# A change to a kernel

A Trainium2 kernel in raw Bass. Each change is traced through the code before it is run; then its result is given, and at the end why.

## The inputs

From the reference program:

~~~python
D_MODEL = 1024
BATCH = 1
SEQ = 256
DEPTH = 1
RMS_EPS = 1e-6
N_MIX_GROUPS = 4
GROUP_W = D_MODEL // N_MIX_GROUPS
D_MIX = N_MIX_GROUPS * GROUP_W
HGRN_HEADS = 4
HGRN_DK = GROUP_W // HGRN_HEADS
HGRN_DV = GROUP_W // HGRN_HEADS
HGRN_CHUNK = 64
S5_CH = 16
S5_GROUPS = GROUP_W // S5_CH
S5_STATE = 64
S5_DT_MIN = 1e-3
S5_DT_MAX = 1e-1
RWKV_HS = 64
RWKV_HEADS = GROUP_W // RWKV_HS
RWKV_W_LORA = 64
RWKV_A_LORA = 64
RWKV_V_LORA = 32
RWKV_G_LORA = 128
RWKV_GN_EPS = 64e-5
RWKV_SIZES = (GROUP_W, GROUP_W, GROUP_W, RWKV_W_LORA, RWKV_A_LORA, RWKV_G_LORA)
RWKV_COLS = 3 * GROUP_W + RWKV_W_LORA + RWKV_A_LORA + RWKV_G_LORA
LRU_HEADS = 4
LRU_HD = GROUP_W // LRU_HEADS
LRU_CONV = 4
LRU_C = 8.0
MOE_GROUPS = 4
MOE_PER_GROUP = 8
N_EXPERTS = MOE_GROUPS * MOE_PER_GROUP
MOE_TOPK = 2
D_EXPERT = 512
COL_SIZES = (GROUP_W, GROUP_W, GROUP_W, GROUP_W, GROUP_W, RWKV_COLS, GROUP_W, GROUP_W)
D_IN = 7 * GROUP_W + RWKV_COLS
~~~

The reference program's inputs, by name, type and shape:

~~~text
x: float32 [1, 256, 1024]
norm1_w: float32 [1, 1024]
w_in: float32 [1, 1024, 2816]
hgrn_lb_logits: float32 [1, 256]
hgrn_norm_w: float32 [1, 256]
s5_lambda_re: float32 [1, 16, 64]
s5_lambda_im: float32 [1, 16, 64]
s5_log_dt: float32 [1, 16]
s5_b_re: float32 [1, 16, 64, 16]
s5_b_im: float32 [1, 16, 64, 16]
s5_c_re: float32 [1, 16, 16, 64]
s5_c_im: float32 [1, 16, 16, 64]
s5_d: float32 [1, 256]
s5_w_glu: float32 [1, 256, 512]
rwkv_mu: float32 [1, 1024]
rwkv_w0: float32 [1, 256]
rwkv_w2: float32 [1, 64, 256]
rwkv_a0: float32 [1, 256]
rwkv_a2: float32 [1, 64, 256]
rwkv_g2: float32 [1, 128, 256]
rwkv_k_k: float32 [1, 256]
rwkv_k_a: float32 [1, 256]
rwkv_r_k: float32 [1, 256]
rwkv_v0: float32 [0, 256]
rwkv_v1: float32 [0, 256, 32]
rwkv_v2: float32 [0, 32, 256]
rwkv_ln_w: float32 [1, 256]
rwkv_ln_b: float32 [1, 256]
lru_conv_w: float32 [1, 4, 256]
lru_conv_b: float32 [1, 256]
lru_wa: float32 [1, 4, 64, 64]
lru_ba: float32 [1, 256]
lru_wx: float32 [1, 4, 64, 64]
lru_bx: float32 [1, 256]
lru_lambda: float32 [1, 256]
merge_gain: float32 [1, 1024]
w_out: float32 [1, 1024, 1024]
norm2_w: float32 [1, 1024]
moe_coarse_w: float32 [1, 1024, 4]
moe_coarse_b: float32 [1, 4]
moe_fine_w: float32 [1, 4, 1024, 8]
moe_fine_b: float32 [1, 4, 8]
moe_w_gate: float32 [1, 32, 1024, 512]
moe_w_up: float32 [1, 32, 1024, 512]
moe_w_down: float32 [1, 32, 512, 1024]
final_norm_w: float32 [1024]
~~~

## The kernel

This version passes the check below. Parts that the changes do not touch are left out, as marked.

~~~python
import math
from contextlib import ExitStack
import concourse.bass as bass
from concourse import mybir
F32 = mybir.dt.float32
I32 = mybir.dt.int32
U32 = mybir.dt.uint32
ALU = mybir.AluOpType
ACT = mybir.ActivationFunctionType
AX = mybir.AxisListType
P = 128
SEQ = 256
D_MODEL = 1024
DC = D_MODEL // P
GROUP_W = 256
NB = GROUP_W // P
TB = SEQ // P
# ... lines 18 to 24 stand in the diff
NCH = SEQ // CH
NM = NB * NCH
RW_C = math.exp(-0.5)
LEVELS = int(math.log2(CH))
HG_LEVELS = (128, 64, 32, 16, 8, 4, 2, 1)
S5_T = 8
# ... lines 31 to 40 left out
TWO_PI = 2 * math.pi
TP1 = 6.28125
TP2 = 0.0019350051879882812
TP3 = TWO_PI - TP1 - TP2
MAGIC = 12582912.0
# ... lines 46 to 60 left out
def build_layer(nc, x, xT, params, small, glu, router, w_in, w_out, norm2_w, final_w, w_gate, w_up, w_down, out, dbg=None):
    with ExitStack() as ctx:
        def sb(name, shape, dt=F32):
            return ctx.enter_context(nc.sbuf_tensor(name, shape, dt))
        def sem(name):
            return ctx.enter_context(nc.semaphore(name))
        ring = sb("ring", [P, UNITS * UNIT])
        spread = sb("spread", [P, 8192])
# ... lines 69 to 73 left out
        lxp = sb("lxp", [P, NB, SEQ + 3])
        kept = {n: sb("kept_" + n, [P, NB, SEQ]) for n in ("hf", "hq", "hi", "su", "lg", "hg")}
        kept["lx"] = lxp
        kept.update(pads)
        ident = sb("ident", [P, P])
        ones = sb("ones", [P, P])
        headsum = sb("headsum", [P, P])
        ident64 = sb("ident64", [P, CH])
        lev = sb("lev", [P, LEVELS, CH])
        m_strict = sb("m_strict", [P, CH])
        m_incl = sb("m_incl", [P, CH])
        xor_i = kept["hg"][:, 0, 0:2 * CH].rearrange("p (a b) -> p a b", a=2).bitcast(I32)
        xor_f = kept["hg"][:, 1, 0:CH]
        cst = sb("cst", [P, 8])
        state = sb("state", [P, 2, NB, CH])
        state_g = sb("state_g", [P, NB, CH])
        rhs_t = sb("rhs_t", [P, NB, CH])
# ... lines 91 to 97 stand in the diff
        iota = kept["hq"][:, 1, 0:SLOTS]
        iota32 = kept["hq"][:, 1, SLOTS:SLOTS + N_EXPERTS]
        rout = kept["hi"][:, :, :].rearrange("p a b -> p (a b)")[:, 0:DC * 36 + 36]
        banks8 = ctx.enter_context(nc.psum_tensor("banks8", [P, 8, 512], F32))
        ps = [banks8[:, i, :] for i in range(8)]
        def w(i, n=1):
            return work[:, i:i + n, :].rearrange("p a b -> p (a b)")
        def w3(i):
            return work[:, i, :].rearrange("p (a b) -> p a b", a=NB)
        def pc(name, j=0):
            a, _ = PCOL[name]
            return par[:, a + j:a + j + 1]
        def pcs(name):
            a, n = PCOL[name]
            return par[:, a:a + n]
        def sc(name):
            a, n = SCOL[name]
            return sml[:, a:a + n]
        def flat(t):
            return t[:, :, :].rearrange("p a b -> p (a b)")
# ... lines 118 to 122 left out
        s_wout = sem("s_wout")
        s_xnat = sem("s_xnat")
# ... lines 125 to 128 left out
        v_own = sem("v_own")
        a_own = sem("a_own")
        g_own = sem("g_own")
        consts = sem("consts")
# ... lines 133 to 139 left out
        proj_kept = sem("proj_kept")
# ... lines 141 to 143 left out
        lora_act = sem("lora_act")
# ... lines 145 to 147 left out
        head_mm = sem("head_mm")
        kk_max = sem("kk_max")
# ... lines 150 to 152 left out
        score_mm = sem("score_mm")
        score_kept = sem("score_kept")
        nat_mm = sem("nat_mm")
        nat_kept = sem("nat_kept")
        lev_m = sem("lev_m")
        lev_p = sem("lev_p")
        lev_pk = sem("lev_pk")
        lev_x = sem("lev_x")
        lev_xk = sem("lev_xk")
        ch_rhs = sem("ch_rhs")
        ch_rhsk = sem("ch_rhsk")
        ch_u = sem("ch_u")
        ch_uk = sem("ch_uk")
        ch_s = sem("ch_s")
        ch_sk = sem("ch_sk")
        ch_y = sem("ch_y")
        y_kept = sem("y_kept")
# ... lines 170 to 175 stand in the diff
        hg_diff = sem("hg_diff")
        hg_e = sem("hg_e")
        hg_scaled = sem("hg_scaled")
# ... lines 179 to 189 left out
        s5_dt = sem("s5_dt")
        s5_th = sem("s5_th")
        s5_trig = sem("s5_trig")
        s5_b = sem("s5_b")
        s5_bt = sem("s5_bt")
        s5_bu = sem("s5_bu")
        s5_rot = sem("s5_rot")
        s5_x = sem("s5_x")
        s5_y = sem("s5_y")
        s5_pre = sem("s5_pre")
        s5_gelu = sem("s5_gelu")
        s5_glu = sem("s5_glu")
        s5_sig = sem("s5_sig")
        lr_sp = sem("lr_sp")
        lr_xc = sem("lr_xc")
        lr_coef = sem("lr_coef")
        lr_mm = sem("lr_mm")
        lr_gates = sem("lr_gates")
        lr_ln = sem("lr_ln")
        lr_sq = sem("lr_sq")
        lr_gelu = sem("lr_gelu")
        mg_sq = sem("mg_sq")
        mg_mm = sem("mg_mm")
        mg_rstd = sem("mg_rstd")
        mixed = sem("mixed")
# ... lines 215 to 254 left out
        cosT = spread[:, 0:2048].rearrange("p (j t) -> p j t", j=S5_T)
        sinT = spread[:, 2048:4096].rearrange("p (j t) -> p j t", j=S5_T)
        s5w = [spread[:, 4096 + 1024 * i:4096 + 1024 * (i + 1)].rearrange("p (j t) -> p j t", j=4) for i in range(4)]
# ... lines 258 to 263 stand in the diff
        def mix_ap(n, b):
            t = mixT[n]
            return t[:, b, 1:SEQ + 1] if n == 2 else t[:, b, :]
        def mix3(n):
            t = mixT[n]
            return t[:, :, 1:SEQ + 1] if n == 2 else t[:, :, :]
# ... lines 270 to 273 left out
        lg = work[:, 12, 0:72].rearrange("p (b n) -> p b n", b=TB)
# ... lines 275 to 299 left out
        def _(sp):
            sp.dma_start(xs[:, :], xT).then_inc(s_x, 16)
            sp.dma_start(par[:, :], params).then_inc(s_x, 16)
            sp.dma_start(win(0), w_in[0]).then_inc(s_win[0], 16)
            sp.dma_start(sml[:, :], small).then_inc(s_small, 16)
            for n in range(1, 11):
                sp.dma_start(win(n), w_in[n]).then_inc(s_win[n], 16)
            def load_unit(u, e, first=False):
                for ab in range(2):
                    src = (wg_d, wg_d, wu_d, wu_d, wd_d, wd_d)[u]
                    sp.dma_start(unit_w(u, ab), src[e + ab, :, (u % 2) * 2048:(u % 2 + 1) * 2048]).then_inc(unit_full[u], 16)
            for u in range(UNITS):
                sp.wait_ge(proj_mm, min(2 * u + 2, 11))
                load_unit(u, 0)
# ... lines 314 to 319 stand in the diff
            sp.dma_start(n2w, norm2_w.partition_broadcast(P)).then_inc(s_rows, 16)
            sp.dma_start(fw, final_w.partition_broadcast(P)).then_inc(s_rows, 16)
            if dbg is not None:
                for n in range(4):
                    sp.dma_start(dbg[n], mix3(n)).then_inc(s_out, 16)
                sp.wait_ge(s_out, 64)
            with sp.Fori(1, PAIRS) as i:
                for u in range(UNITS):
                    sp.wait_ge(unit_free[u], i)
                    load_unit(u, 2 * i)
            sp.wait_ge(routed, 2)
# ... lines 331 to 343 left out
        def _(pool):
            G = nc.gpsimd
            n = [0]
            def link(ins, s=None):
                n[0] += 1
                ins.then_inc(g_own, 1)
                pool.wait_ge(g_own, n[0])
# ... lines 351 to 387 left out
        def _(pe):
# ... lines 389 to 394 left out
            for g in range(11):
# ... lines 396 to 405 left out
                if g == 2:
# ... lines 407 to 413 left out
                    for b in range(NB):
                        i = mm(ps[4][:, b * SEQ:(b + 1) * SEQ], g2[:, b * P:(b + 1) * P], pads["wag"][:, 1, 1:SEQ + 1], start=True, stop=True)
                    i.then_inc(lora_mm, 1)
                    pe.wait_ge(kk_sq, 1)
                    mm(ps[5], headsum[:, :], w(8), start=True, stop=True).then_inc(head_mm, 1)
# ... lines 419 to 426 stand in the diff
                        r = slice(64 * h, 64 * h + 64)
# ... lines 428 to 435 stand in the diff
                if k == 2:
                    pe.wait_ge(score_kept, 1)
                for m in range(NM):
                    for h in range(2):
                        r = slice(64 * h, 64 * h + 64)
                        b, c = m // NCH, m % NCH
                        src = pads["v"][r, b, 1 + c * CH:1 + (c + 1) * CH] if k == 0 else w(1 + k)[r, m * CH:(m + 1) * CH]
                        i = mm(ps[banks[k]][r, m * CH:(m + 1) * CH], src, ident64[r, :], start=True, stop=True)
                i.then_inc(nat_mm, 1)
            for l in range(LEVELS):
                pe.wait_ge(lev_m, l + 1)
                if l >= 1:
                    pe.wait_ge(lev_xk, 2 * l)
                if l == 0:
                    pe.wait_ge(score_kept, 4)
                for m in range(NM):
                    for h in range(2):
# ... lines 453 to 458 stand in the diff
                        for h in range(2):
                            r = slice(64 * h, 64 * h + 64)
                            i = mm(ps[4][r, m * CH:(m + 1) * CH], w(12)[r, m * CH:(m + 1) * CH], w(13)[r, m * CH:(m + 1) * CH], start=True, stop=True)
                    i.then_inc(lev_x, 1)
                for m in range(NM):
                    for h in range(2):
# ... lines 465 to 471 stand in the diff
                    pe.wait_ge(ch_sk, 2 * c)
                for b in range(NB):
                    m = b * NCH + c
# ... lines 475 to 480 left out
                i.then_inc(ch_rhs, 1)
                pe.wait_ge(ch_rhsk, c + 1)
# ... lines 483 to 487 left out
                i.then_inc(ch_u, 1)
                pe.wait_ge(ch_uk, c + 1)
                if c < NCH - 1:
                    for b in range(NB):
                        m = b * NCH + c
                        for h in range(2):
                            r = slice(64 * h, 64 * h + 64)
                            o = ps[5][r, b * CH:(b + 1) * CH]
# ... lines 496 to 565 stand in the diff
                for tb in range(TB):
                    i = pe.transpose(ps[5][:, tb * 256 + b * P:tb * 256 + (b + 1) * P], kept["hi"][:, b, tb * P:(tb + 1) * P], ident[:, :])
            i.then_inc(hg_vt, 1)
            pe.wait_ge(hg_vn, 1)
            for li, L in enumerate(HG_LEVELS):
                pe.wait_ge(hg_scaled, li + 1)
                if li >= 4:
                    pe.wait_ge(hg_sck, li - 3)
# ... lines 574 to 729 left out
        def _(act):
            A = nc.scalar
            n_own = [0]
            def link(ins):
                n_own[0] += 1
                ins.then_inc(a_own, 1)
                act.wait_ge(a_own, n_own[0])
            act.wait_ge(consts, 1)
            act.wait_ge(s_x, 32)
            A.activation(w(0, 2), xs[:, 0:1024], ACT.Square).then_inc(sq_act, 1)
            def inv_sqrt(src, dst, eps_col, scale, ready):
                link(A.activation(dst, src, ACT.Ln, bias=cst[:, eps_col:eps_col + 1], scale=scale))
                A.activation(dst, dst, ACT.Exp, scale=-0.5).then_inc(ready, 1)
            act.wait_ge(ms_mm, 1)
            inv_sqrt(ps[2][:, 0:SEQ], rstd[:, :], 0, 1.0 / D_MODEL, rstd1)
            def keep(g):
                name = GROUPS[g]
                act.wait_ge(proj_mm, g + 1)
                src = ps[g % 2].rearrange("p (b t) -> p b t", b=NB)
# ... lines 749 to 755 stand in the diff
            A.activation(pads["wag"][:, 1, 1:SEQ + 1], pads["wag"][:, 1, 1:SEQ + 1], ACT.Sigmoid).then_inc(wag_act, 1)
            keep(2)
            act.wait_ge(lora_mm, 1)
            for b in range(NB):
                A.activation(w3(9)[:, b, :], ps[2][:, b * SEQ:(b + 1) * SEQ], ACT.Sigmoid, bias=pc("w0", b)).then_inc(lora_act, 1)
            for b in range(NB):
                A.activation(w3(10)[:, b, :], ps[3][:, b * SEQ:(b + 1) * SEQ], ACT.Sigmoid, bias=pc("a0", b)).then_inc(lora_act, 1)
            A.copy(w(15), ps[4]).then_inc(lora_act, 1)
# ... lines 764 to 766 left out
            A.activation(w(12), w(11), ACT.Exp, scale=-RW_C).then_inc(rw_exp, 1)
            A.activation(w(13), w(11), ACT.Exp, scale=RW_C).then_inc(rw_exp, 1)
            act.wait_ge(rw_cum, 2)
            A.activation(w(14), w(9), ACT.Exp, scale=-RW_C).then_inc(rw_exp, 1)
            act.wait_ge(kk_max, 1)
            link(A.activation(w(8), w(8), ACT.Ln, scale=2.0 ** 20))
            A.activation(w(8), w(8), ACT.Exp, scale=-0.5, bias=cst[:, 1:2]).then_inc(kk_inv, 1)
# ... lines 774 to 834 stand in the diff
            A.copy(w(14), ps[5]).then_inc(hg_vn, 1)
            for k, L in enumerate(HG_LEVELS):
                act.wait_ge(hg_diff, k + 1)
                d = w(13).rearrange("p (n two l) -> p n two l", two=2, l=L)
                A.activation(d[:, :, 0, :], d[:, :, 0, :], ACT.Exp, scale=-1.0).then_inc(hg_e, 1)
                A.activation(d[:, :, 1, :], d[:, :, 1, :], ACT.Exp).then_inc(hg_e, 1)
            act.wait_ge(hg_omm, 1)
            link(A.activation(w(0), ps[2], ACT.Ln, bias=cst[:, 0:1], scale=1.0 / HEAD))
            A.activation(w(0), w(0), ACT.Exp, scale=-0.5).then_inc(hg_orstd, 1)
            merge(3)
            for tb in range(TB):
                act.wait_ge(h_ready, 2 * tb + 2)
                A.activation(w(14 + 2 * tb, 2), hN[:, tb, :], ACT.Square, accum_out=col[:, 8 + tb:9 + tb]).then_inc(n2_ss, 1)
# ... lines 848 to 877 left out
            for tb in range(TB):
                act.wait_ge(fin_ss, tb + 1)
                link(A.activation(col[:, 14 + tb:15 + tb], col[:, 12 + tb:13 + tb], ACT.Ln, bias=cst[:, 0:1], scale=1.0 / D_MODEL))
                A.activation(col[:, 14 + tb:15 + tb], col[:, 14 + tb:15 + tb], ACT.Exp, scale=-0.5).then_inc(fin_rstd, 1)
        @block.vector
        def _(dve):
            V = nc.vector
            tt, ts, stt = V.tensor_tensor, V.tensor_scalar, V.scalar_tensor_tensor
            MUL, ADD, SUB = ALU.mult, ALU.add, ALU.subtract
            count = {}
            def link(ins, s=v_own):
                count[id(s)] = count.get(id(s), 0) + 1
                ins.then_inc(s, 1)
                dve.wait_ge(s, count[id(s)])
            dve.wait_ge(s_x, 32)
            link(tt(w(2, 2), xs[:, 1024:2048], xs[:, 1024:2048], MUL), sq_dve)
# ... lines 894 to 899 stand in the diff
                for b in range(NB):
                    ins = stt(t[:, b, 1:SEQ + 1], w3(17)[:, b, :], pc("mu", mu + b), t[:, b, 1:SEQ + 1], MUL, ADD)
                    link(ins, wag_mixed if name == "wag" and b == 1 else v_own)
# ... lines 903 to 908 left out
            dve.wait_ge(proj_kept, 1)
            shift_mix("wag", 6)
            dve.wait_ge(consts, 3)
# ... lines 912 to 946 left out
            def by_chunk(t):
                return t.rearrange("p (m t) -> p m t", m=NM)
            dve.wait_ge(rw_exp, 3)
            link(stt(AR[:, :, 0, :], by_chunk(w(7)), -1.0, by_chunk(w(14)), MUL, MUL))
            for b in range(NB):
                link(tt(AR[:, b * NCH:(b + 1) * NCH, 1, :], r3[:, b, :].rearrange("p (c t) -> p c t", t=CH),
                        w3(12)[:, b, :].rearrange("p (c t) -> p c t", t=CH), MUL))
            link(V.tensor_copy(gend[:, :], by_chunk(w(12))[:, :, CH - 1]))
            link(tt(w(2), w(6), w(13), MUL))
# ... lines 956 to 1050 stand in the diff
                return (hi[:, :, 16:32].unsqueeze(3).broadcast_to([P, S5_T, 16, 16]),
                        lo[:, :, 0:16].unsqueeze(2).broadcast_to([P, S5_T, 16, 16]))
            c4, s4 = (t.rearrange("p j (a b) -> p j a b", a=16) for t in (cosT, sinT))
            tmp = spread[:, 4096:6144].rearrange("p (j a b) -> p j a b", j=S5_T, a=16)
            link(tt(c4, *outer(cs, cs), MUL))
            link(tt(tmp, *outer(sn, sn), MUL))
            link(tt(cosT, cosT, tmp.rearrange("p j a b -> p j (a b)"), SUB))
# ... lines 1058 to 1063 stand in the diff
            link(ts(S[4], S[4], -1.0, None, ADD))
            link(tt(S[5], S[1], sn[:, :, 1], MUL))
            link(tt(S[6], lr, lr, MUL))
# ... lines 1067 to 1078 left out
            dve.wait_ge(consts, 5)
# ... lines 1080 to 1083 left out
            for k, (p1, p2, op) in enumerate((("bre", "bim", SUB), ("bim", "bre", ADD))):
                link(tt(t1, by_tile(p1), S[8].unsqueeze(2).broadcast_to([P, S5_T, 16]), MUL))
                link(tt(t2, by_tile(p2), S[9].unsqueeze(2).broadcast_to([P, S5_T, 16]), MUL))
                dst = bnat[k].rearrange("p (j c) -> p j c", j=S5_T)
# ... lines 1088 to 1129 stand in the diff
            link(ts(w(17), w(0), 1e-18, None, ALU.max), hg_f)
            link(tt(hq, hq, w(13), MUL))
            link(V.tensor_copy(hf, w(1)))
# ... lines 1133 to 1135 left out
            lam = w(17)
# ... lines 1137 to 1155 left out
            for k in range(LEVELS):
                li = k + 2
                dve.wait_ge(hg_sc, li + 1)
                src = banks8[:, 2 * (li % 2):2 * (li % 2) + 2, 0:256].rearrange("p e (n t) -> p e n t", n=4)
# ... lines 1160 to 1171 left out
            link(tt(w(1), ps[6], w(2), ADD))
            link(tt(w(0), w(1), w(1), MUL), hg_osq)
            dve.wait_ge(hg_orstd, 1)
# ... lines 1175 to 1181 stand in the diff
                    dve.wait_ge(wo_mm, 2 * tb + n + 1)
                    part = hN[:, tb, n * 512:(n + 1) * 512]
                    link(tt(part, ps[2 + 2 * tb + n], part, ADD), h_ready)
# ... lines 1185 to 1190 left out
            dve.wait_ge(consts, 6)
# ... lines 1192 to 1357 left out
~~~

## The check

Each version is built for the chip and then run in the instruction-level simulator with its race detector on. The run must end, and the outputs must be finite and agree with the reference within bounds. A version can fail by a data race, a semaphore race, a deadlock, NaN or inf, wrong values, a read of memory that it has not written, or a refusal by the build. The simulator fills memory that was never written with NaN and refuses most reads of bytes that still belong to an earlier tile.

## Change 1, to the kernel above

~~~diff
--- before.py
+++ after.py
@@ -18,7 +18,7 @@
 HEAD = 64
 RMS_EPS = 1e-6
 GN_EPS = 64e-5
-GROUPS = ["wag", "k", "r", "v", "hf", "hq", "hi", "su", "lx", "lg", "hg"]
+GROUPS = ["wag", "k", "r", "v", "su", "lx", "lg", "hf", "hq", "hi", "hg"]
 FIRST_COLUMN = {"hq": 0, "hf": 256, "hi": 512, "hg": 768, "su": 1024, "r": 1280, "k": 1536, "v": 1792,
                 "wag": 2048, "lg": 2304, "lx": 2560}
 CH = 64
@@ -91,7 +91,6 @@
         u_t = sb("u_t", [P, NB, CH])
         gend = sb("gend", [P, NM])
         rstd = sb("rstd", [P, SEQ])
-        rst2 = rstd
         col = sb("col", [P, 64])
         s5c = sb("s5c", [P, 16, S5_T])
         prefix = kept["hq"][:, 0, 0:P]
@@ -170,6 +169,7 @@
         gn_mm = sem("gn_mm")
         gn_sq = sem("gn_sq")
         gn_rstd = sem("gn_rstd")
+        rw_done = sem("rw_done")
         hg_gates = sem("hg_gates")
         hg_f = sem("hg_f")
         hg_ln = sem("hg_ln")
@@ -258,6 +258,8 @@
         ang, angk = (spread[:, 6144 + 512 * i:6144 + 512 * (i + 1)].rearrange("p (r j n) -> p r j n", r=2, j=S5_T) for i in range(2))
         glu_w = xs[:, 0:1024].rearrange("p (b n) -> p b n", b=NB)
         bt_s5 = xs[:, 1024:1536].rearrange("p (k b n) -> p k b n", k=2, b=NB)
+        s5_act = s5w[2].rearrange("p j t -> p (j t)")[:, 0:512].rearrange("p (b t) -> p b t", b=NB)
+        s5_gate = s5w[3].rearrange("p j t -> p (j t)")[:, 0:512]
         bnat = [spread[:, 7680 + 256 * i:7680 + 256 * (i + 1)] for i in range(2)]
         cx = xs[:, 1536:2048].rearrange("p (k j c) -> p k j c", k=2, j=S5_T)
         mixT = [kept["hg"], kept["su"], pads["wag"], kept["lg"]]
@@ -314,6 +316,7 @@
             sp.dma_start(xs[:, 0:1024], glu).then_inc(s_xnat, 16)
             sp.wait_ge(s5_glu, 1)
             sp.dma_start(hN, x.rearrange("(b p) d -> p b d", p=P)).then_inc(s_xnat, 16)
+            sp.wait_ge(mg_sq, 2)
             sp.dma_start(wo, w_out.rearrange("(c p) n -> p c n", p=P)).then_inc(s_wout, 16)
             sp.wait_ge(mixed, 4)
             sp.dma_start(rout, router).then_inc(s_rows, 16)
@@ -419,8 +422,43 @@
                 if g == 4:
                     pe.wait_ge(rk_ready, 2)
                     mm(ps[6], headsum[:, :], w(4), start=True, stop=True).then_inc(head_mm, 1)
+                if g == 7:
+                    pe.wait_ge(lr_xc, 1)
+                    pe.wait_ge(lora_act, 5)
+                    pe.wait_ge(kk_max, 1)
+                    for k, name in enumerate(("lwa", "lwx")):
+                        wt = sc(name)
+                        for bb in range(NB):
+                            for h in range(2):
+                                q = slice(64 * h, 64 * h + 64)
+                                i = mm(ps[4 + k][q, bb * SEQ:(bb + 1) * SEQ], wt[q, bb * 64:(bb + 1) * 64], w3(7)[q, bb, :], start=True, stop=True)
+                    i.then_inc(lr_mm, 1)
+            def merge(n):
+                pe.wait_ge(mg_sq, n + 1)
+                if n >= 1:
+                    pe.wait_ge(mg_rstd, n)
+                for b in range(NB):
+                    i = mm(ps[7][:, 0:SEQ], ones[:, :], w(17)[:, b * SEQ:(b + 1) * SEQ], start=b == 0, stop=b == NB - 1)
+                i.then_inc(mg_mm, 1)
+            def s5_inputs(half):
+                for jj in range(4):
+                    for k in range(2):
+                        j = half * 4 + jj
+                        r = slice(32 * jj, 32 * jj + 32)
+                        i = mm(ps[(0, 1, 2, 7)[jj]][:, k * SEQ:(k + 1) * SEQ], bt_s5[r, k, j // 4, :],
+                               kept["su"][r, j // 4, :], start=True, stop=True)
+                i.then_inc(s5_bu, 1)
+            def s5_outputs(half):
+                pe.wait_ge(s5_x, half + 1)
+                for jj in range(4):
+                    j = half * 4 + jj
+                    o = ps[6][32 * jj:32 * jj + 32, half * SEQ:(half + 1) * SEQ]
+                    mm(o, cx[:, 0, j, :], s5w[0][:, jj, :], start=True, stop=False)
+                    i = mm(o, cx[:, 1, j, :], s5w[1][:, jj, :], start=False, stop=True)
+                i.then_inc(s5_y, 1)
             AR = w(0, 2).rearrange("p (m r t) -> p m r t", m=NM, r=2)
             pe.wait_ge(scaled, 1)
+            pe.wait_ge(lr_gates, 4)
             for k, src in enumerate((w(2), w(3))):
                 for m in range(NM):
                     for h in range(2):
@@ -428,8 +466,17 @@
                         i = mm(ps[2 + 2 * k + m // 4][r, (m % 4) * 128:(m % 4 + 1) * 128], src[r, m * CH:(m + 1) * CH],
                                AR[r, m, :, :].rearrange("p r t -> p (r t)"), start=True, stop=True)
                 i.then_inc(score_mm, 1)
+            pe.wait_ge(s5_b, 1)
+            pe.wait_ge(consts, 2)
+            pe.wait_ge(proj_kept, 11)
+            for k in range(2):
+                for b in range(NB):
+                    i = pe.transpose(ps[0][:, (2 * k + b) * P:(2 * k + b + 1) * P], bnat[k][:, b * P:(b + 1) * P], ident[:, :])
+            i.then_inc(s5_bu, 1)
+            merge(0)
             pe.wait_ge(head_mm, 2)
             pe.wait_ge(rk_ready, 3)
+            pe.wait_ge(mg_rstd, 1)
             pe.wait_ge(vconst, 1)
             banks = (6, 7, 2)
             for k in range(3):
@@ -453,6 +500,13 @@
                         r = slice(64 * h, 64 * h + 64)
                         i = mm(ps[3][r, m * CH:(m + 1) * CH], w(14)[r, m * CH:(m + 1) * CH], w(11)[r, m * CH:(m + 1) * CH], start=True, stop=True)
                 i.then_inc(lev_p, 1)
+                if l == 0:
+                    pe.wait_ge(s5_bt, 1)
+                    pe.wait_ge(nat_kept, 3)
+                    s5_inputs(0)
+                if l == 3:
+                    s5_outputs(0)
+                    s5_inputs(1)
                 pe.wait_ge(lev_pk, l + 1)
                 if l < LEVELS - 1:
                     for m in range(NM):
@@ -465,7 +519,7 @@
                         r = slice(64 * h, 64 * h + 64)
                         i = mm(ps[5][r, m * CH:(m + 1) * CH], w(13)[r, m * CH:(m + 1) * CH], w(12)[r, m * CH:(m + 1) * CH], start=True, stop=True)
                 i.then_inc(lev_x, 1)
-            pe.wait_ge(nat_kept, 3)
+            s5_outputs(1)
             pe.wait_ge(lev_xk, 2 * LEVELS - 1)
             for c in range(NCH):
                 if c >= 1:
@@ -496,70 +550,30 @@
                             mm(o, w(5)[r, m * CH:(m + 1) * CH], u_t[r, b, :], start=True, stop=False)
                             i = mm(o, w(6)[r, m * CH:(m + 1) * CH], w(4)[r, m * CH:(m + 1) * CH], start=False, stop=True)
                     i.then_inc(ch_s, 1)
-                if c == 0:
-                    pe.wait_ge(nat_kept, 3)
                 for b in range(NB):
                     m = b * NCH + c
                     for h in range(2):
                         r = slice(64 * h, 64 * h + 64)
-                        o = ps[6][r, m * CH:(m + 1) * CH]
+                        o = ps[0][r, m * CH:(m + 1) * CH]
                         mm(o, u_t[r, b, :], w(9)[r, m * CH:(m + 1) * CH], start=True, stop=False)
                         i = mm(o, w(4)[r, m * CH:(m + 1) * CH], w(10)[r, m * CH:(m + 1) * CH], start=False, stop=c == 0)
                         if c >= 1:
                             i = mm(o, state[r, c % 2, b, :], AR[r, m, 1, :], start=False, stop=True)
                 i.then_inc(ch_y, 1)
+                if c == 0:
+                    pe.wait_ge(s5_gelu, 1)
+                    pe.wait_ge(s_xnat, 16)
+                    for ob in range(4):
+                        for b in range(NB):
+                            i = mm(ps[1 + ob // 2][:, (ob % 2) * SEQ:(ob % 2 + 1) * SEQ], glu_w[:, b, ob * P:(ob + 1) * P],
+                                   s5_act[:, b, :], start=b == 0, stop=b == NB - 1)
+                    i.then_inc(s5_glu, 1)
+                if c == 2:
+                    merge(1)
             pe.wait_ge(y_kept, 1)
-            mm(ps[2], headsum[:, :], w(17), start=True, stop=True).then_inc(gn_mm, 1)
+            mm(ps[4], headsum[:, :], w(17), start=True, stop=True).then_inc(gn_mm, 1)
             pe.wait_ge(gn_sq, 1)
-            mm(ps[3], headsum[:, :], w(13), start=True, stop=True).then_inc(gn_mm, 1)
-            def merge(n):
-                pe.wait_ge(mg_sq, n + 1)
-                if n >= 1:
-                    pe.wait_ge(mg_rstd, n)
-                for b in range(NB):
-                    i = mm(ps[7][:, 0:SEQ], ones[:, :], w(17)[:, b * SEQ:(b + 1) * SEQ], start=b == 0, stop=b == NB - 1)
-                i.then_inc(mg_mm, 1)
-            merge(0)
-            pe.wait_ge(lr_xc, 1)
-            for k, name in enumerate(("lwa", "lwx")):
-                wt = sc(name)
-                for b in range(NB):
-                    for h in range(2):
-                        r = slice(64 * h, 64 * h + 64)
-                        i = mm(ps[4 + k][r, b * SEQ:(b + 1) * SEQ], wt[r, b * 64:(b + 1) * 64], w3(0)[r, b, :], start=True, stop=True)
-            i.then_inc(lr_mm, 1)
-            merge(1)
-            pe.wait_ge(s5_b, 1)
-            pe.wait_ge(consts, 2)
-            for k in range(2):
-                for b in range(NB):
-                    i = pe.transpose(ps[2][:, (2 * k + b) * P:(2 * k + b + 1) * P], bnat[k][:, b * P:(b + 1) * P], ident[:, :])
-            i.then_inc(s5_bu, 1)
-            pe.wait_ge(s5_bt, 1)
-            for half in range(2):
-                if half == 1:
-                    pe.wait_ge(s5_rot, 1)
-                for jj in range(4):
-                    for k in range(2):
-                        j = half * 4 + jj
-                        r = slice(32 * jj, 32 * jj + 32)
-                        i = mm(ps[2 + jj][:, k * SEQ:(k + 1) * SEQ], bt_s5[r, k, j // 4, :],
-                               kept["su"][r, j // 4, :], start=True, stop=True)
-                i.then_inc(s5_bu, 1)
-                pe.wait_ge(s5_x, half + 1)
-                for jj in range(4):
-                    j = half * 4 + jj
-                    o = ps[6][32 * jj:32 * jj + 32, half * SEQ:(half + 1) * SEQ]
-                    mm(o, cx[:, 0, j, :], s5w[0][:, jj, :], start=True, stop=False)
-                    i = mm(o, cx[:, 1, j, :], s5w[1][:, jj, :], start=False, stop=True)
-                i.then_inc(s5_y, 1)
-            pe.wait_ge(s5_gelu, 1)
-            pe.wait_ge(s_xnat, 16)
-            for ob in range(4):
-                for b in range(NB):
-                    i = mm(ps[2 + ob // 2][:, (ob % 2) * SEQ:(ob % 2 + 1) * SEQ], glu_w[:, b, ob * P:(ob + 1) * P],
-                           w3(16)[:, b, :], start=b == 0, stop=b == NB - 1)
-            i.then_inc(s5_glu, 1)
+            mm(ps[5], headsum[:, :], w(13), start=True, stop=True).then_inc(gn_mm, 1)
             merge(2)
             pe.wait_ge(hg_v, 1)
             for b in range(NB):
@@ -749,7 +763,14 @@
                 t = kept[name]
                 off = {"wag": 1, "k": 1, "r": 1, "v": 1, "lx": 3}.get(name, 0)
                 A.copy(t[:, :, off:off + SEQ], src).then_inc(proj_kept, 1)
+            link(A.activation(col[:, 0:2], pcs("lam"), ACT.Exp, scale=-1.0))
+            A.activation(s5c[:, 0, :], pcs("ldt"), ACT.Exp).then_inc(s5_dt, 1)
+            act.wait_ge(s5_th, 1)
+            A.activation(s5c[:, 1, :], s5c[:, 1, :], ACT.Exp).then_inc(s5_dt, 1)
+            A.activation(col[:, 0:2], col[:, 0:2], ACT.Ln, bias=cst[:, 3:4]).then_inc(lr_sp, 1)
             keep(0)
+            act.wait_ge(s5_th, 2)
+            A.activation(ang, ang, ACT.Sin).then_inc(s5_trig, 1)
             keep(1)
             act.wait_ge(wag_mixed, 1)
             A.activation(pads["wag"][0:64, 0, 1:SEQ + 1], pads["wag"][0:64, 0, 1:SEQ + 1], ACT.Tanh).then_inc(wag_act, 1)
@@ -774,61 +795,56 @@
             keep(5)
             keep(6)
             keep(7)
+            act.wait_ge(lr_mm, 1)
+            for b in range(NB):
+                A.activation(w3(8)[:, b, :], ps[4][:, b * SEQ:(b + 1) * SEQ], ACT.Sigmoid, bias=pc("ba", b)).then_inc(lr_gates, 1)
+            for b in range(NB):
+                A.activation(w3(9)[:, b, :], ps[5][:, b * SEQ:(b + 1) * SEQ], ACT.Sigmoid, bias=pc("bx", b)).then_inc(lr_gates, 1)
+            act.wait_ge(lr_coef, 1)
+            act.wait_ge(lr_gates, 4)
+            for b in range(NB):
+                A.activation(w3(10)[:, b, :], w3(8)[:, b, :], ACT.Tanh, scale=col[:, 2 + b:3 + b]).then_inc(lr_gates, 1)
+            for b in range(NB):
+                A.activation(w3(8)[:, b, :], w3(8)[:, b, :], ACT.Exp, scale=col[:, 4 + b:5 + b]).then_inc(lr_gates, 1)
+            A.activation(kept["lg"][:, :, :], kept["lg"][:, :, :], ACT.Gelu_apprx_tanh).then_inc(lr_gelu, 1)
             keep(8)
+            act.wait_ge(lr_ln, 1)
+            link(A.activation(w(10), w(10), ACT.Ln))
+            A.activation(w(10), w(10), ACT.Exp, scale=0.5).then_inc(lr_sq, 1)
             keep(9)
             keep(10)
+            act.wait_ge(s5_bu, 1)
+            A.copy(bt_s5.rearrange("p a b c -> p (a b c)"), ps[0]).then_inc(s5_bt, 1)
+            def merge(n):
+                act.wait_ge(mg_mm, n + 1)
+                if n:
+                    act.wait_ge(mixed, n)
+                link(A.activation(rstd[:, :], ps[7][:, 0:SEQ], ACT.Ln, bias=cst[:, 0:1], scale=1.0 / GROUP_W))
+                A.activation(rstd[:, :], rstd[:, :], ACT.Exp, scale=-0.5).then_inc(mg_rstd, 1)
+            merge(0)
             for k in range(3):
                 act.wait_ge(nat_mm, k + 1)
                 A.copy(w(4 + k), ps[(6, 7, 2)[k]]).then_inc(nat_kept, 1)
             for l in range(LEVELS):
                 act.wait_ge(lev_p, l + 1)
                 A.copy(w(13), ps[3]).then_inc(lev_pk, 1)
+            act.wait_ge(s5_pre, 1)
+            A.activation(s5_act, s5_act, ACT.Gelu_apprx_tanh).then_inc(s5_gelu, 1)
+            act.wait_ge(s5_glu, 1)
+            A.activation(s5_gate, ps[2], ACT.Sigmoid).then_inc(s5_sig, 1)
+            merge(1)
             act.wait_ge(ch_y, NCH)
-            A.copy(w(17), ps[6]).then_inc(y_kept, 1)
+            A.copy(w(17), ps[0]).then_inc(y_kept, 1)
             act.wait_ge(gn_mm, 2)
-            link(A.activation(w(14), ps[3], ACT.Ln, bias=cst[:, 2:3], scale=1.0 / HEAD))
+            link(A.activation(w(14), ps[5], ACT.Ln, bias=cst[:, 2:3], scale=1.0 / HEAD))
             A.activation(w(14), w(14), ACT.Exp, scale=-0.5).then_inc(gn_rstd, 1)
-            def merge(n):
-                act.wait_ge(mg_mm, n + 1)
-                link(A.activation(rst2[:, :], ps[7][:, 0:SEQ], ACT.Ln, bias=cst[:, 0:1], scale=1.0 / GROUP_W))
-                A.activation(rst2[:, :], rst2[:, :], ACT.Exp, scale=-0.5).then_inc(mg_rstd, 1)
-            merge(0)
-            link(A.activation(col[:, 0:2], pcs("lam"), ACT.Exp, scale=-1.0))
-            A.activation(col[:, 0:2], col[:, 0:2], ACT.Ln, bias=cst[:, 3:4]).then_inc(lr_sp, 1)
-            act.wait_ge(lr_mm, 1)
-            for b in range(NB):
-                A.activation(w3(1)[:, b, :], ps[4][:, b * SEQ:(b + 1) * SEQ], ACT.Sigmoid, bias=pc("ba", b)).then_inc(lr_gates, 1)
-            for b in range(NB):
-                A.activation(w3(2)[:, b, :], ps[5][:, b * SEQ:(b + 1) * SEQ], ACT.Sigmoid, bias=pc("bx", b)).then_inc(lr_gates, 1)
-            act.wait_ge(lr_coef, 1)
-            act.wait_ge(lr_gates, 4)
-            for b in range(NB):
-                A.activation(w3(3)[:, b, :], w3(1)[:, b, :], ACT.Tanh, scale=col[:, 2 + b:3 + b]).then_inc(lr_gates, 1)
-            for b in range(NB):
-                A.activation(w3(1)[:, b, :], w3(1)[:, b, :], ACT.Exp, scale=col[:, 4 + b:5 + b]).then_inc(lr_gates, 1)
-            act.wait_ge(lr_ln, 1)
-            link(A.activation(w(3), w(3), ACT.Ln))
-            A.activation(w(3), w(3), ACT.Exp, scale=0.5).then_inc(lr_sq, 1)
-            A.activation(kept["lg"][:, :, :], kept["lg"][:, :, :], ACT.Gelu_apprx_tanh).then_inc(lr_gelu, 1)
-            merge(1)
-            A.activation(s5c[:, 0, :], pcs("ldt"), ACT.Exp).then_inc(s5_dt, 1)
-            act.wait_ge(s5_th, 1)
-            A.activation(s5c[:, 1, :], s5c[:, 1, :], ACT.Exp).then_inc(s5_dt, 1)
-            act.wait_ge(s5_th, 2)
-            A.activation(ang, ang, ACT.Sin).then_inc(s5_trig, 1)
-            act.wait_ge(s5_bu, 1)
-            A.copy(bt_s5.rearrange("p a b c -> p (a b c)"), ps[2]).then_inc(s5_bt, 1)
-            act.wait_ge(s5_pre, 1)
-            A.activation(w(16), w(16), ACT.Gelu_apprx_tanh).then_inc(s5_gelu, 1)
-            act.wait_ge(s5_glu, 1)
-            A.activation(w(15), ps[3], ACT.Sigmoid).then_inc(s5_sig, 1)
+            merge(2)
+            act.wait_ge(rw_done, 1)
             for name, slot in (("hq", 13), ("hi", 14)):
                 A.activation(w(slot), flat(kept[name]), ACT.Sigmoid).then_inc(hg_gates, 1)
-            act.wait_ge(mg_rstd, 2)
             A.activation(w(0), flat(kept["hf"]), ACT.Sigmoid).then_inc(hg_gates, 1)
             A.activation(w(1), flat(kept["hf"]), ACT.Sigmoid, scale=-1.0).then_inc(hg_gates, 1)
             A.activation(w(2), flat(kept["hg"]), ACT.Sigmoid).then_inc(hg_gates, 1)
-            merge(2)
             act.wait_ge(hg_f, 1)
             A.activation(w(17), w(17), ACT.Ln).then_inc(hg_ln, 1)
             act.wait_ge(hg_vt, 1)
@@ -894,6 +910,24 @@
             dve.wait_ge(rstd1, 1)
             for c in range(DC):
                 link(stt(xT_t[:, c, :], xT_t[:, c, :], pc("norm1", c), rstd[:, :], MUL, MUL), xn_ready)
+            dve.wait_ge(s5_dt, 1)
+            lr, li = pcs("lr"), pcs("li")
+            link(tt(s5c[:, 1, :], lr, s5c[:, 0, :], MUL), s5_th)
+            th, kf = s5c[:, 2, :], s5c[:, 3, :]
+            link(tt(th, li, s5c[:, 0, :], MUL))
+            def reduce_angle(a, k):
+                link(ts(k, a, 1.0 / TWO_PI, MAGIC, MUL, ADD))
+                link(ts(k, k, -MAGIC, None, ADD))
+                for part in (TP1, TP2, TP3):
+                    link(stt(a, k, -part, a, MUL, ADD))
+            reduce_angle(th, kf)
+            dve.wait_ge(consts, 4)
+            for r in range(2):
+                link(tt(ang[:, r, :, :], ang[:, r, :, :], th.unsqueeze(2).broadcast_to([P, S5_T, 32]), MUL))
+            link(ts(ang[:, 1, :, :], ang[:, 1, :, :], math.pi / 2, None, ADD))
+            af = ang.rearrange("p r j n -> p (r j n)")
+            reduce_angle(af, angk.rearrange("p r j n -> p (r j n)"))
+            link(ts(af, af, 3.141592, -3.141592, ALU.min, ALU.max), s5_th)
             def shift_mix(name, mu):
                 t = pads[name]
                 link(tt(w3(17), t[:, :, 0:SEQ], t[:, :, 1:SEQ + 1], SUB))
@@ -956,95 +990,23 @@
             link(tt(w(3), w(5), w(13), MUL), scaled)
             dve.wait_ge(head_mm, 2)
             link(tt(w3(16), ps[6].rearrange("p (b t) -> p b t", b=NB), v3, MUL), rk_ready)
-            for k in range(2):
-                dve.wait_ge(score_mm, k + 1)
-                for q in range(2):
-                    src = ps[2 + 2 * k + q].rearrange("p (m r t) -> p m r t", m=4, r=2)
-                    ms = slice(4 * q, 4 * q + 4)
-                    link(tt(by_chunk(w(7 + k))[:, ms, :], src[:, :, 0, :], m_strict[:, :].unsqueeze(1).broadcast_to([P, 4, CH]), MUL))
-                    link(tt(by_chunk(w(9 + k))[:, ms, :], src[:, :, 1, :], m_incl[:, :].unsqueeze(1).broadcast_to([P, 4, CH]), MUL), score_kept)
-            link(V.tensor_copy(by_chunk(w(11)), ident64[:, :].unsqueeze(1).broadcast_to([P, NM, CH])))
-            link(V.tensor_copy(by_chunk(w(12)), ident64[:, :].unsqueeze(1).broadcast_to([P, NM, CH])))
-            for l in range(LEVELS):
-                link(tt(by_chunk(w(14)), by_chunk(w(7)), lev[:, l, :].unsqueeze(1).broadcast_to([P, NM, CH]), MUL), lev_m)
-                if l < LEVELS - 1:
-                    dve.wait_ge(lev_x, 2 * l + 1)
-                    link(tt(w(11), ps[4], w(11), ADD), lev_xk)
-                    dve.wait_ge(lev_x, 2 * l + 2)
-                else:
-                    dve.wait_ge(lev_x, 2 * l + 1)
-                link(tt(w(12), ps[5], w(12), ADD), lev_xk)
-            gend3 = gend[:, :].rearrange("p (b c) -> p b c", b=NB)
-            for c in range(NCH):
-                if 1 <= c < NCH - 1:
-                    for b in range(NB):
-                        link(ts(state_g[:, b, :], state[:, c % 2, b, :], gend3[:, b, c:c + 1], None, MUL))
-                dve.wait_ge(ch_rhs, c + 1)
-                link(V.tensor_copy(rhs_t[:, :, :].rearrange("p b t -> p (b t)"), ps[3][:, 0:P]), ch_rhsk)
-                dve.wait_ge(ch_u, c + 1)
-                link(V.tensor_copy(u_t[:, :, :].rearrange("p b t -> p (b t)"), ps[4][:, 0:P]), ch_uk)
-                if c < NCH - 1:
-                    dve.wait_ge(ch_s, c + 1)
-                    for b in range(NB):
-                        nxt, src, g = state[:, (c + 1) % 2, b, :], ps[5][:, b * CH:(b + 1) * CH], gend3[:, b, c:c + 1]
-                        link(ts(nxt, src, g, None, MUL) if c == 0 else stt(nxt, src, g, state_g[:, b, :], MUL, ADD), ch_sk)
-            dve.wait_ge(gn_mm, 1)
-            link(stt(w(17), ps[2], -1.0 / HEAD, w(17), MUL, ADD))
-            link(tt(w(13), w(17), w(17), MUL), gn_sq)
-            dve.wait_ge(gn_rstd, 1)
-            link(tt(w(17), w(17), w(14), MUL))
-            for b in range(NB):
-                link(ts(w3(17)[:, b, :], w3(17)[:, b, :], pc("ln_w", b), pc("ln_b", b), MUL, ADD))
-            link(tt(w(17), w(17), w(16), ADD))
-            link(tt(mix3(2), w3(17), w3(15), MUL))
-            def merge(n, k):
+            def merge_square(k):
                 link(tt(w3(17), mix3(k), mix3(k), MUL), mg_sq)
+            def merge_scale(n, k):
                 dve.wait_ge(mg_rstd, n + 1)
                 for b in range(NB):
-                    link(stt(mix_ap(k, b), mix_ap(k, b), pc("gain", 2 * k + b), rst2[:, :], MUL, MUL), mixed if b else v_own)
-            merge(0, 2)
-            dve.wait_ge(proj_kept, 9)
-            for b in range(NB):
-                link(ts(w3(0)[:, b, :], lxp[:, b, 0:SEQ], pc("conv", b), pc("conv_b", b), MUL, ADD))
+                    link(stt(mix_ap(k, b), mix_ap(k, b), pc("gain", 2 * k + b), rstd[:, :], MUL, MUL), mixed if b else v_own)
+            dve.wait_ge(proj_kept, 6)
+            dve.wait_ge(head_mm, 2)
+            for b in range(NB):
+                link(ts(w3(7)[:, b, :], lxp[:, b, 0:SEQ], pc("conv", b), pc("conv_b", b), MUL, ADD))
             for j in range(1, 4):
                 for b in range(NB):
-                    link(stt(w3(0)[:, b, :], lxp[:, b, j:j + SEQ], pc("conv", 2 * j + b), w3(0)[:, b, :], MUL, ADD),
+                    link(stt(w3(7)[:, b, :], lxp[:, b, j:j + SEQ], pc("conv", 2 * j + b), w3(7)[:, b, :], MUL, ADD),
                          lr_xc if (j, b) == (3, 1) else v_own)
             dve.wait_ge(lr_sp, 1)
             link(ts(col[:, 2:4], col[:, 0:2], 8.0, None, MUL))
             link(ts(col[:, 4:6], col[:, 0:2], -8.0, None, MUL), lr_coef)
-            dve.wait_ge(lr_gates, 6)
-            link(ts(w(3), w(3), 1e-18, None, ALU.max))
-            link(ts(w(4), w(3), 1.0, None, ADD))
-            link(V.reciprocal(w(4), w(4)))
-            link(stt(w(3), w(3), 2.0, w(4), MUL, MUL), lr_ln)
-            link(tt(w(2), w(2), w(0), MUL))
-            dve.wait_ge(lr_gates, 8)
-            link(V.memset(w3(1)[:, 1, 0:1], 0.0))
-            dve.wait_ge(lr_sq, 1)
-            link(tt(w(4), w(2), w(3), MUL))
-            link(V.tensor_tensor_scan(w(5), w(1), w(4), 0.0, MUL, ADD))
-            dve.wait_ge(lr_gelu, 1)
-            link(tt(flat(kept["lg"]), flat(kept["lg"]), w(5), MUL))
-            merge(1, 3)
-            dve.wait_ge(s5_dt, 1)
-            lr, li = pcs("lr"), pcs("li")
-            link(tt(s5c[:, 1, :], lr, s5c[:, 0, :], MUL), s5_th)
-            th, kf = s5c[:, 2, :], s5c[:, 3, :]
-            link(tt(th, li, s5c[:, 0, :], MUL))
-            def reduce_angle(a, k):
-                link(ts(k, a, 1.0 / TWO_PI, MAGIC, MUL, ADD))
-                link(ts(k, k, -MAGIC, None, ADD))
-                for part in (TP1, TP2, TP3):
-                    link(stt(a, k, -part, a, MUL, ADD))
-            reduce_angle(th, kf)
-            dve.wait_ge(consts, 4)
-            for r in range(2):
-                link(tt(ang[:, r, :, :], ang[:, r, :, :], th.unsqueeze(2).broadcast_to([P, S5_T, 32]), MUL))
-            link(ts(ang[:, 1, :, :], ang[:, 1, :, :], math.pi / 2, None, ADD))
-            af = ang.rearrange("p r j n -> p (r j n)")
-            reduce_angle(af, angk.rearrange("p r j n -> p (r j n)"))
-            link(ts(af, af, 3.141592, -3.141592, ALU.min, ALU.max), s5_th)
             dve.wait_ge(s5_trig, 1)
             sn, cs = ang[:, 0, :, :], ang[:, 1, :, :]
             def outer(hi, lo):
@@ -1058,6 +1020,12 @@
             link(tt(s4, *outer(sn, cs), MUL))
             link(tt(tmp, *outer(cs, sn), MUL))
             link(tt(sinT, sinT, tmp.rearrange("p j a b -> p j (a b)"), ADD))
+            dve.wait_ge(lr_gates, 6)
+            link(ts(w(10), w(10), 1e-18, None, ALU.max))
+            link(ts(w(13), w(10), 1.0, None, ADD))
+            link(V.reciprocal(w(13), w(13)))
+            link(stt(w(10), w(10), 2.0, w(13), MUL, MUL), lr_ln)
+            link(tt(w(9), w(9), w(7), MUL))
             dve.wait_ge(s5_dt, 2)
             S = [s5c[:, k, :] for k in range(16)]
             link(tt(S[4], S[1], cs[:, :, 1], MUL))
@@ -1088,42 +1056,101 @@
                 for h in range(2):
                     r = slice(64 * h, 64 * h + 64)
                     link(tt(dst[r, :, 16 * h:16 * h + 16], t1[r], t2[r], op))
+            dve.wait_ge(lr_gates, 8)
+            link(V.memset(w3(8)[:, 1, 0:1], 0.0))
+            dve.wait_ge(lr_sq, 1)
+            link(tt(w(13), w(9), w(10), MUL))
+            link(V.tensor_tensor_scan(w(14), w(8), w(13), 0.0, MUL, ADD))
+            dve.wait_ge(lr_gelu, 1)
+            link(tt(flat(kept["lg"]), flat(kept["lg"]), w(14), MUL))
+            merge_square(3)
             dve.wait_ge(proj_kept, 11)
             link(V.memset(cx, 0.0))
             for h in range(2):
                 r = slice(64 * h, 64 * h + 64)
                 link(V.tensor_copy(cx[r, 0, :, 16 * h:16 * h + 16], by_tile("cre")[r]))
                 link(ts(cx[r, 1, :, 16 * h:16 * h + 16], by_tile("cim")[r], -1.0, None, MUL), s5_b if h else v_own)
-            for half in range(2):
+            for k in range(2):
+                dve.wait_ge(score_mm, k + 1)
+                for q in range(2):
+                    src = ps[2 + 2 * k + q].rearrange("p (m r t) -> p m r t", m=4, r=2)
+                    ms = slice(4 * q, 4 * q + 4)
+                    link(tt(by_chunk(w(7 + k))[:, ms, :], src[:, :, 0, :], m_strict[:, :].unsqueeze(1).broadcast_to([P, 4, CH]), MUL))
+                    link(tt(by_chunk(w(9 + k))[:, ms, :], src[:, :, 1, :], m_incl[:, :].unsqueeze(1).broadcast_to([P, 4, CH]), MUL), score_kept)
+            def s5_states(half, part):
                 j0 = half * 4
                 C4, S4 = cosT[:, j0:j0 + 4, :], sinT[:, j0:j0 + 4, :]
-                dve.wait_ge(s5_bu, half + 2)
-                if half:
-                    dve.wait_ge(s5_y, 1)
-                br, bi = banks8[:, 2:6, 0:SEQ], banks8[:, 2:6, SEQ:2 * SEQ]
-                link(tt(s5w[0], br, C4, MUL))
-                link(tt(s5w[2], bi, S4, MUL))
-                link(tt(s5w[1], bi, C4, MUL))
-                link(tt(s5w[3], br, S4, MUL), s5_rot)
-                link(tt(s5w[0], s5w[0], s5w[2], ADD))
-                link(tt(s5w[1], s5w[1], s5w[3], SUB))
-                for jj in range(4):
-                    mag = s5c[:, 1, j0 + jj:j0 + jj + 1].broadcast_to([P, SEQ])
-                    link(V.tensor_tensor_scan(s5w[2][:, jj, :], mag, s5w[0][:, jj, :], 0.0, MUL, ADD))
-                    link(V.tensor_tensor_scan(s5w[3][:, jj, :], mag, s5w[1][:, jj, :], 0.0, MUL, ADD))
-                link(tt(s5w[0], s5w[2], C4, MUL))
-                link(tt(s5w[1], s5w[2], S4, MUL))
-                link(tt(s5w[2], s5w[3], S4, MUL))
-                link(tt(s5w[0], s5w[0], s5w[2], SUB))
-                link(tt(s5w[3], s5w[3], C4, MUL))
-                link(tt(s5w[1], s5w[1], s5w[3], ADD), s5_x)
+                if part == 0:
+                    dve.wait_ge(s5_bu, half + 2)
+                    if half:
+                        dve.wait_ge(s5_y, 1)
+                    for jj in range(4):
+                        bank = ps[(0, 1, 2, 7)[jj]]
+                        for out_k, in_k, tab_ in ((0, 0, C4), (2, 1, S4), (1, 1, C4), (3, 0, S4)):
+                            ins = tt(s5w[out_k][:, jj, :], bank[:, in_k * SEQ:(in_k + 1) * SEQ], tab_[:, jj, :], MUL)
+                            link(ins, s5_rot if (jj, out_k) == (3, 3) else v_own)
+                    link(tt(s5w[0], s5w[0], s5w[2], ADD))
+                    link(tt(s5w[1], s5w[1], s5w[3], SUB))
+                if part == 1:
+                    for jj in range(4):
+                        mag = s5c[:, 1, j0 + jj:j0 + jj + 1].broadcast_to([P, SEQ])
+                        link(V.tensor_tensor_scan(s5w[2][:, jj, :], mag, s5w[0][:, jj, :], 0.0, MUL, ADD))
+                        link(V.tensor_tensor_scan(s5w[3][:, jj, :], mag, s5w[1][:, jj, :], 0.0, MUL, ADD))
+                    link(tt(s5w[0], s5w[2], C4, MUL))
+                    link(tt(s5w[1], s5w[2], S4, MUL))
+                if part == 2:
+                    link(tt(s5w[2], s5w[3], S4, MUL))
+                    link(tt(s5w[0], s5w[0], s5w[2], SUB))
+                    link(tt(s5w[3], s5w[3], C4, MUL))
+                    link(tt(s5w[1], s5w[1], s5w[3], ADD), s5_x)
+            link(V.tensor_copy(by_chunk(w(11)), ident64[:, :].unsqueeze(1).broadcast_to([P, NM, CH])))
+            link(V.tensor_copy(by_chunk(w(12)), ident64[:, :].unsqueeze(1).broadcast_to([P, NM, CH])))
+            for l in range(LEVELS):
+                link(tt(by_chunk(w(14)), by_chunk(w(7)), lev[:, l, :].unsqueeze(1).broadcast_to([P, NM, CH]), MUL), lev_m)
+                if l == 0:
+                    merge_scale(0, 3)
+                s5_states(l // 3, l % 3)
+                if l < LEVELS - 1:
+                    dve.wait_ge(lev_x, 2 * l + 1)
+                    link(tt(w(11), ps[4], w(11), ADD), lev_xk)
+                    dve.wait_ge(lev_x, 2 * l + 2)
+                else:
+                    dve.wait_ge(lev_x, 2 * l + 1)
+                link(tt(w(12), ps[5], w(12), ADD), lev_xk)
             dve.wait_ge(s5_y, 2)
             for b in range(NB):
-                link(stt(w3(16)[:, b, :], kept["su"][:, b, :], pc("s5d", b), ps[6][:, b * SEQ:(b + 1) * SEQ], MUL, ADD),
+                link(stt(s5_act[:, b, :], kept["su"][:, b, :], pc("s5d", b), ps[6][:, b * SEQ:(b + 1) * SEQ], MUL, ADD),
                      s5_pre if b else v_own)
-            dve.wait_ge(s5_sig, 1)
-            link(tt(flat(kept["su"]), ps[2], w(15), MUL))
-            merge(2, 1)
+            gend3 = gend[:, :].rearrange("p (b c) -> p b c", b=NB)
+            for c in range(NCH):
+                if 1 <= c < NCH - 1:
+                    for b in range(NB):
+                        link(ts(state_g[:, b, :], state[:, c % 2, b, :], gend3[:, b, c:c + 1], None, MUL))
+                dve.wait_ge(ch_rhs, c + 1)
+                link(V.tensor_copy(rhs_t[:, :, :].rearrange("p b t -> p (b t)"), ps[3][:, 0:P]), ch_rhsk)
+                dve.wait_ge(ch_u, c + 1)
+                link(V.tensor_copy(u_t[:, :, :].rearrange("p b t -> p (b t)"), ps[4][:, 0:P]), ch_uk)
+                if c < NCH - 1:
+                    dve.wait_ge(ch_s, c + 1)
+                    for b in range(NB):
+                        nxt, src, g = state[:, (c + 1) % 2, b, :], ps[5][:, b * CH:(b + 1) * CH], gend3[:, b, c:c + 1]
+                        link(ts(nxt, src, g, None, MUL) if c == 0 else stt(nxt, src, g, state_g[:, b, :], MUL, ADD), ch_sk)
+                if c == 1:
+                    dve.wait_ge(s5_sig, 1)
+                    link(tt(flat(kept["su"]), ps[1], s5_gate, MUL))
+                    merge_square(1)
+            merge_scale(1, 1)
+            dve.wait_ge(gn_mm, 1)
+            link(stt(w(17), ps[4], -1.0 / HEAD, w(17), MUL, ADD))
+            link(tt(w(13), w(17), w(17), MUL), gn_sq)
+            dve.wait_ge(gn_rstd, 1)
+            link(tt(w(17), w(17), w(14), MUL), rw_done)
+            for b in range(NB):
+                link(ts(w3(17)[:, b, :], w3(17)[:, b, :], pc("ln_w", b), pc("ln_b", b), MUL, ADD))
+            link(tt(w(17), w(17), w(16), ADD))
+            link(tt(mix3(2), w3(17), w3(15), MUL))
+            merge_square(2)
+            merge_scale(2, 2)
             dve.wait_ge(hg_gates, 5)
             hq, hf, hi, hg = (flat(kept[n]) for n in ("hq", "hf", "hi", "hg"))
             link(tt(hi, hi, w(14), MUL), hg_v)
@@ -1175,7 +1202,8 @@
             link(tt(w(1), w(1), w(0), MUL))
             for b in range(NB):
                 link(stt(kept["hg"][:, b, :], w3(1)[:, b, :], pc("hnorm", b), kept["hg"][:, b, :], MUL, MUL))
-            merge(3, 0)
+            merge_square(0)
+            merge_scale(3, 0)
             dve.wait_ge(s_xnat, 32)
             for tb in range(TB):
                 for n in range(2):
~~~

### Trace

1. Hunks in order.
 - `GROUPS`: su, lx, lg move to positions 4, 5, 6; hf, hq, hi to 7, 8, 9.
 - `rst2` goes; `rstd` serves directly.
 - New semaphore `rw_done`.
 - `s5_act` and `s5_gate` are the first 512 columns of `s5w[2]` and `s5w[3]`.
 - SP: `wo` load waits `mg_sq` 2.
 - PE: LRU matmuls at g == 7 (banks 4, 5); S5 transposes into bank 0; S5 inputs in banks 0, 1, 2, 7 inside the level loop; y in bank 0; GLU in banks 1, 2; group norm in banks 4, 5; merges 0 and 1 earlier.
 - ACT: S5 and LRU activations move forward.
 - DVE: the same, with LRU in w(7..10), w(13), w(14); merge split into square and scale.

2. Group positions. lx is index 5, so `dve.wait_ge(proj_kept, 6)` is its copy. su (index 4) and bank 0's last use (g = 10) are covered on PE by `proj_kept` 11. wag, k, r, v keep positions 0 to 3. The host packing of `w_in` is left out.

3. Early S5. DVE waits `s5_dt` 1, issued by ACT after `inv_sqrt`, and raises `s5_th` 1. ACT raises `s5_dt` 2, then `lr_sp`, then keeps group 0, then waits `s5_th` 2. DVE needs only `consts` 4 between. Could Pool be blocked before `consts` 4? The Pool body is left out. `pcs(...)` reads `par`, which both engines have behind `s_x` 32.

4. LRU at g == 7. Does PE overwrite a live bank 4 or 5? `lora_act` 5 is the copy of bank 4, and `kk_max` follows the DVE use of bank 5. `lr_xc` needs `head_mm` 2 (PE at g == 4) and `proj_kept` 6, neither produced after g == 7, so no cycle arises. ACT's `lr_mm` wait stands after `keep(7)`; PE then needs up to `proj_kept` 9 for later groups, which `keep(8)` supplies after `lr_coef`. DVE raises `lr_coef` before any wait on later ACT work.

5. Work slots. DVE writes w(7) after its own reads for AR. ACT writes w(8), w(9), w(10) after `lr_mm`, which follows `lr_xc`, which follows the linked DVE reads of the RWKV values there. w(13) and w(14) are written by DVE after `scaled` and AR. w(15) and w(16) must survive until the RWKV tail: S5 now uses `s5_gate` and `s5_act` in their place. `t1` and `t2` are defined in left-out lines, so their place is not shown.

6. ACT reads `kept["lg"]` for Gelu after `keep(6)` on the same queue. `act.wait_ge(lr_gates, 4)` waits for the completion of later ACT instructions, and the Trainium skill's PSUM page gives ScalarE a strict FIFO queue. That closes the read. In-place Exp on w(8) follows the same wait.

7. Scores write banks 2 to 5. `pe.wait_ge(lr_gates, 4)` means ACT has finished banks 4 and 5. DVE writes w(7..10) with masked scores only after `lr_gates` 8, `lr_sq` and `lr_gelu`, so LRU's readers are done.

8. S5 preparation. `s5_b` comes after `proj_kept` 11; PE transposes `bnat` into bank 0. `bt_s5` and `cx` lie in `xs` 1024 to 2048, whose projection reads end with group 10. `bnat` overlaps `s5w[3]` (7168 to 8192): DVE's first write there waits `s5_bu` 2, after the transposes. `ang` overlaps `s5w[2]`: DVE's own earlier reads are linked.

9. merge(0). Square of lg is `mg_sq` 1, PE fills bank 7, ACT writes `rstd`; PE waits `mg_rstd` 1 before nat k = 1 uses bank 7. DVE scales at l = 0, `mixed` 1. No engine is stopped: PE's merge(0) and ACT's merge(0) both precede nat.

10. Level loop by hand, LEVELS = 6.
 - l = 0: PE raises `lev_p` 1, waits `s5_bt` 1 and `nat_kept` 3 (frees 2, 6, 7), fills 0, 1, 2, 7, `s5_bu` 2. DVE part 0 waits `s5_bu` 2, then `lev_x` 1.
 - l = 2: part 2 raises `s5_x` 1.
 - l = 3: PE waits `s5_x` 1, writes bank 6, `s5_y` 1, then inputs again, `s5_bu` 3. The removed `s5_rot` wait is implied by `s5_x` 1, a later linked DVE instruction. DVE half 1 waits `s5_bu` 3 and `s5_y` 1 before overwriting `s5w`.
 - l = 5: `s5_x` 2; PE's `s5_outputs(1)` runs after the loop.
 Lev banks 3, 4, 5 stay apart from S5's banks. Accumulations in bank 6 use separate quadrants per `jj`, and half 0's group is closed before half 1's start.

11. The four-way products take one PSUM operand each, and (0, br·C), (2, bi·S), (1, bi·C), (3, br·S) match the old four.

12. Chunk loop.
 - c = 0: y goes to bank 0, free since `s5_x` 2. PE then waits `s5_gelu`; DVE issued `s5_pre` before its chunk loop, and ACT reaches Gelu after six `lev_pk`. Banks 1 and 2 take the GLU.
 - c = 1: DVE waits `s5_sig`, reads bank 1, raises `mg_sq` 2; ACT's gate reads bank 2.
 - c = 2: PE merge(1) in bank 7, then c = 3. ACT merge(1) waits `mixed` 1, already given, before overwriting `rstd`.
 - End: ACT waits `ch_y` 4 and copies bank 0 into w(17); PE's reads of w(17) were complete at `mg_mm` 2.

13. Is group norm safe in banks 4 and 5? PE waited `ch_uk` 4 for bank 4, and at c = 3 `ch_sk` 6 for bank 5. DVE reads bank 4, ACT bank 5.

14. Tail. ACT merge(2) needs `mg_sq` 3 and `mixed` 2; DVE supplies both before waiting `mg_rstd` 3. w(13), w(14) are rewritten after `gn_mm` 2 and `rw_done` 1. The removed `mg_rstd` 2 wait stood before ACT's writes of w(0), w(1), which held LRU; now those hold AR, read last by the `ch_y` 4 matmuls.

15. DMA. hN waits `s5_glu`, after PE's reads of `glu_w`, `bt_s5` and `cx`. If `wo` covers `spread`, its last reader is DVE's `s5_gate` product, linked before `mg_sq` 2. Both aliases are in left-out lines.

16. Weighing. No printed line shows an open race or cycle. The riskiest access is reusing bank 7 and `rstd` for interleaved merges; `pe.wait_ge(mg_rstd, 1)`, `pe.wait_ge(nat_kept, 3)` and `act.wait_ge(mixed, n)` are among the waits that close it. The remaining doubt is in unseen lines: Pool's constants, `t1`/`t2`, and any leftover `rst2`. The forecast is a pass.

Verdict before the run: it passes the check (chance of passing: 82 in 100).

### Result

The version passed the check.

## Why change 1 passed

A near version failed with a data race:

~~~text
RaceCondition: Single-core race (core 0)
WRITE(spread) without proper synchronization with prior op WRITE(spread) which is Activation instruction #56, but this WRITE is only synchronized with Activation instructions through #55. The current op is SDMA packets on HWDGE queue of SP (qSPDynamicHW) engines 0,1,2,3,4,5,6,7,8,9,10,11,12,13,14,15 (#28 on engine 0).
Prior Instruction I-1635 : ACT Activation wait:S[s5_glu]>=1 out=[dt.float32@spread_set+7168:[[8192, 128], [1, 512]]] in=[dt.float32@banks8_set+1024:[[4096, 128], [1, 512]], 0, 1, 0] func=ActivationFunctionType.Sigmoid  update:S[s5_sig]++1
[cut]
~~~

From that version to this one:

~~~diff
--- before.py
+++ after.py
@@ -317,4 +317,5 @@
             sp.wait_ge(s5_glu, 1)
             sp.dma_start(hN, x.rearrange("(b p) d -> p b d", p=P)).then_inc(s_xnat, 16)
+            sp.wait_ge(mg_sq, 2)
             sp.dma_start(wo, w_out.rearrange("(c p) n -> p c n", p=P)).then_inc(s_wout, 16)
             sp.wait_ge(mixed, 4)
~~~

The place most easily broken is `spread`. The change moves the S5 gate there: `s5_gate` is the first 512 columns of `s5w[3]`, which starts at 4096 + 3·1024 = 7168, and ACT writes it with `A.activation(s5_gate, ps[2], ACT.Sigmoid).then_inc(s5_sig, 1)`.

The near version lacks `sp.wait_ge(mg_sq, 2)`. Its message names the pair: the Sigmoid at `spread_set+7168`, waiting `s5_glu` >= 1, against an SP-queue DMA write to `spread`. By the diff, that DMA is the `wo` load, the one behind the added line: the `hN` load, the other one between `s5_glu` and `mixed` 4, stays ahead of that line in the version that passes. SP's earlier `sp.wait_ge(s5_glu, 1)` shows only that PE finished the GLU matmuls; the Sigmoid starts on that same count, so nothing orders it against the load.

With the line, DVE's `dve.wait_ge(s5_sig, 1)` precedes the linked product that reads `s5_gate`, and `merge_square(1)` then raises `mg_sq` to 2. The load therefore follows both the ACT write and the DVE read. Before the change the gate lay in `w(15)`, so `s5_glu` did not have to protect it.

The rule comes from the message and the code: a DMA on SP's queue that overwrites a buffer must wait on a count reached after the compute engines' last access to that buffer.

The trace in hindsight. Step 15 decided it: `wo` waits `mg_sq` 2, after the DVE product that reads `s5_gate`. It left "If `wo` covers `spread`" open; the near version's message settles that an SP load writes those bytes.

Step 16 misplaced the risk: "The riskiest access is reusing bank 7 and `rstd`". The near version failed on `spread`.

Step 9 holds: the wait on `mg_rstd` 1 stands before the whole nat loop, k = 0 included, so it also comes before k = 1 uses bank 7.

Steps 3, 5 and 15 leaned on left-out lines: Pool's constants, `t1`/`t2`, the aliases. The pass settles that no leftover `rst2` broke the build and no deadlock or detected race came from those lines in the simulator; a chip run is not run.

To carry over. When a change moves a temporary into a buffer that a later DMA overwrites, check that the DMA's wait counts an event after the temporary's last write and read, not merely the event that lets the temporary be written.
